# A change to a kernel

A Trainium2 kernel in raw Bass. Each change is traced through the code before it is run; then its result is given, and at the end why.

## The inputs

From the reference program:

~~~python
D_MODEL = 2048
BATCH = 1
SEQ = 256
DEPTH = 1
HEAD_DIM = 64
SWA_Q_HEADS = D_MODEL // (2 * HEAD_DIM)
SWA_KV_HEADS = max(1, SWA_Q_HEADS // 8)
SWA_GROUP = SWA_Q_HEADS // SWA_KV_HEADS
SWA_WINDOW = 128
SWA_BLOCK = 128
MOBA_HEADS = D_MODEL // (2 * HEAD_DIM)
MOBA_BLOCK = 256
MOBA_TOPK = 3
MOBA_Q_CHUNK = 32
N_HEADS = SWA_Q_HEADS + MOBA_HEADS
D_SWA = SWA_Q_HEADS * HEAD_DIM
D_SWA_KV = SWA_KV_HEADS * HEAD_DIM
D_MOBA = MOBA_HEADS * HEAD_DIM
D_MIX = D_SWA + D_MOBA
D_QKV = D_SWA + 2 * D_SWA_KV + 3 * D_MOBA
SPLIT_POINTS = [D_SWA, D_SWA + D_SWA_KV, D_SWA + 2 * D_SWA_KV,
                D_SWA + 2 * D_SWA_KV + D_MOBA, D_SWA + 2 * D_SWA_KV + 2 * D_MOBA]
REL_BUCKETS = 32
REL_MAX_DISTANCE = 2048
N_GROUPS = 4
EXPERTS_PER_GROUP = 8
N_EXPERTS = N_GROUPS * EXPERTS_PER_GROUP
D_EXPERT = 512
EXPERT_TOPK = 2
EPS = 1e-6
NEG = -1e30
SCALE = 1.0 / math.sqrt(HEAD_DIM)
kernel_name = 'hybrid_swa_sink_moba_hmoe_adaln'
_drawn_inputs = setup_inputs
def setup_inputs(seed: int = 0) -> dict:
    key = jax.random.key(seed)
    ks = jax.random.split(key, 20)
    def nrm(k, shape, scale):
        return jax.random.normal(k, shape, jnp.float32) * scale
    d = D_MODEL
    return {
        'x': nrm(ks[0], (BATCH, SEQ, d), 1.0),
        'c': nrm(ks[1], (BATCH, d), 1.0),
        'rel_bias': nrm(ks[2], (REL_BUCKETS, N_HEADS), 0.5),
        'w_ada': nrm(ks[3], (DEPTH, d, 6 * d), 0.5 * d ** -0.5),
        'b_ada': nrm(ks[4], (DEPTH, 6 * d), 0.1),
        'norm1_g': 1.0 + nrm(ks[5], (DEPTH, d), 0.02),
        'norm2_g': 1.0 + nrm(ks[6], (DEPTH, d), 0.02),
        'w_qkv': nrm(ks[7], (DEPTH, d, D_QKV), d ** -0.5),
        'attn_sinks': nrm(ks[8], (DEPTH, SWA_Q_HEADS), 0.5),
        'swa_out_g': 1.0 + nrm(ks[9], (DEPTH, D_SWA), 0.02),
        'moba_out_g': 1.0 + nrm(ks[10], (DEPTH, D_MOBA), 0.02),
        'w_o': nrm(ks[11], (DEPTH, D_MIX, d), D_MIX ** -0.5),
        'w_group': nrm(ks[12], (DEPTH, d, N_GROUPS), d ** -0.5),
        'b_group': nrm(ks[13], (DEPTH, N_GROUPS), 0.01),
        'w_expert_router': nrm(ks[14], (DEPTH, d, N_EXPERTS), d ** -0.5),
        'b_expert_router': nrm(ks[15], (DEPTH, N_EXPERTS), 0.01),
        'w_gate': nrm(ks[16], (DEPTH, N_EXPERTS, d, D_EXPERT), d ** -0.5),
        'w_up': nrm(ks[17], (DEPTH, N_EXPERTS, d, D_EXPERT), d ** -0.5),
        'w_down': nrm(ks[18], (DEPTH, N_EXPERTS, D_EXPERT, d), D_EXPERT ** -0.5),
        'final_g': 1.0 + nrm(ks[19], (d,), 0.02),
    }
def setup_inputs(seed=0):
    import zlib
    import numpy as np
    out = dict(_drawn_inputs(seed))
    spreads = {}
    factors = {'norm1_g': 6.597,
     'norm2_g': 4.979,
     'attn_sinks': 8.0,
     'swa_out_g': 8.0,
     'moba_out_g': 8.0,
     'b_group': 8.0,
     'b_expert_router': 27.238,
     'final_g': 8.372}
    for name, (base, spread) in spreads.items():
        noise = np.random.default_rng([zlib.crc32(name.encode()), seed]).standard_normal(out[name].shape)
        drawn = base * np.exp(spread * noise) if base else spread * noise
        out[name] = __import__('jax').numpy.asarray(drawn.astype(out[name].dtype))
    for name, factor in factors.items():
        out[name] = (out[name] * factor).astype(out[name].dtype)
    return out
~~~

## The kernel

This version passes the check below. Parts that the changes do not touch are left out, as marked.

~~~python
import math
from contextlib import ExitStack
import numpy as np
import concourse.bass as bass
from concourse import mybir
F32 = mybir.dt.float32
I32 = mybir.dt.int32
ALU = mybir.AluOpType
ACT = mybir.ActivationFunctionType
AX = mybir.AxisListType
P = 128
D = 2048
T = 256
H = T // P
KT = D // P
HD = 64
NHA, NHB = 16, 16
NH = NHA + NHB
KVA = 2
# ... lines 20 to 23 left out
E = G * EPG
FE = 512
NR = G + E
SLOTS = 64
# ... lines 28 to 31 left out
RING = 8
SLOT = 4096
CW = 256
QT = 4
QC = QT * P
# ... lines 37 to 39 left out
HALF = D // 2
# ... lines 41 to 43 left out
def rel_bucket(dist):
    n = np.maximum(dist, 0)
    exact = BUCKETS // 2
    nf = np.maximum(n, 1).astype(np.float32)
    large = exact + (np.log(nf / np.float32(exact)) / np.float32(math.log(MAX_DIST / exact))
                     * np.float32(BUCKETS - exact)).astype(np.int32)
    return np.where(n < exact, n, np.minimum(large, BUCKETS - 1))
# ... lines 51 to 56 left out
C_ID, C_TRI, C_ONE = 0, P, 2 * P
C_IOTA = 3 * P
C_DG = C_IOTA + SLOTS
C_DE = C_DG + G
C_REV = C_DE + EPG
C_N = C_REV + P
PAIRS = 2 * T
ROUNDS = T // SLOTS
def constants():
    c = np.zeros((P, C_N + PAIRS), np.float32)
    c[:, C_ID:C_ID + P] = np.eye(P)
# ... lines 68 to 74 stand in the diff
    dist = 255 - np.arange(UL)
    line = np.zeros((BUCKETS, 2 * UL), np.float32)
    line[rel_bucket(dist), np.arange(UL)] = -1.0 * (dist >= 0)
    bad = np.zeros((NH, UL), np.float32)
    bad[:NHA, (dist < 0) | (dist >= WINDOW)] = -NEG
# ... lines 80 to 95 left out
ROW_NO = {row: n + 1 for n, row in enumerate(ROWS)}
# ... lines 97 to 154 left out
def layer_kernel(nc, x, c, rel_bias, w_ada, b_ada, norm1_g, norm2_g, w_qkv, attn_sinks, swa_out_g,
# ... lines 156 to 169 left out
    with ExitStack() as ctx:
        def sb(name, n, dt=F32):
            return ctx.enter_context(nc.sbuf_tensor(name, [P, n], dt))
        def sem(name):
            return ctx.enter_context(nc.semaphore(name))
# ... lines 175 to 178 left out
        W = sb("W", 7424)
# ... lines 180 to 183 left out
        idr = sb("idr", H * P)
        sm = sb("sm", 665)
        ovi = sb("ovi", 1, I32)
        base_i = sb("base_i", ROUNDS * E, I32)
        PS = ctx.enter_context(nc.psum_tensor("PS", [P, 8, 512], F32))
# ... lines 189 to 196 left out
        x1 = r3[:, :].rearrange("p (h n) -> p h n", h=H)
        acc = x1
        hTc = r12[:, 0:KT * PAIRS].rearrange("p (k n) -> p k n", n=PAIRS)
# ... lines 200 to 209 left out
        sums = [W[:, 4864:4864 + T], W[:, 1024:1024 + T]]
        rowsA, rowsB = W[:, 6400:6400 + T], W[:, 6400 + T:6400 + 2 * T]
        line = W[0:NH, o:o + 2 * UL]
        relb = W[0:BUCKETS, o + 2 * UL:o + 2 * UL + NH]
        u_sb = W[0:NH, o + 2 * UL + NH:o + 3 * UL + NH]
        vrow = W[:, 4736:4864]
        wr = W[:, 3328:3328 + KT * NR].rearrange("p (t n) -> p t n", n=NR)
        wrA = W[:, 1280:1280 + KT * HD].rearrange("p (t n) -> p t n", n=HD)
        pick = W[:, 2924:2924 + NR]
        wrB = W[:, 4480:4480 + KT * NR]
        lgT = W[:, 5056:5056 + T]
        abT = W[0:2 * KT, 2688:2688 + P]
        rb, rbs, bw = (W[:, 2816 + NR * i:2816 + NR * (i + 1)] for i in range(3))
        sqt = W[:, 0:4 * T].rearrange("p (b t) -> p b t", t=T)
        sqsum = gysq[:, 2 * T:3 * T]
        RT0 = 2304
        yd = W[:, 0:D]
        EQ = W[:, 2048:2560].rearrange("p (h n) -> p h n", h=H)
        selg = W[:, 3584:4096].rearrange("p (h n) -> p h n", h=H)
        selT = W[:, 4096:4352]
        ex, hid = [W[:, 4352 + T * i:4352 + T * (i + 1)] for i in range(2)]
        hidT = W[:, 5120:5376].rearrange("p (b n) -> p b n", b=2)
        g2b = W[:, 5376:5376 + D]
        junk = W[:, 0:D]
# ... lines 234 to 241 stand in the diff
        ones = cst[:, C_ONE:C_ONE + P]
        iota = cst[:, C_IOTA:C_IOTA + SLOTS]
        at = [0]
        def small(n):
            at[0] += n
            assert at[0] <= 665
            return sm[:, at[0] - n:at[0]]
        ssum, rstd = small(H), small(H)
# ... lines 250 to 252 left out
        A1, B1, B2, A2 = small(KT), small(KT), small(KT), small(KT)
# ... lines 254 to 256 left out
        nmx, psum_, rden = (small(NH * 2).rearrange("p (h t) -> p h t", t=2) for _ in range(3))
        esink = small(NHA * 2).rearrange("p (h t) -> p h t", t=2)
        part = small(H * 4).rearrange("p (h c) -> p h c", h=H)
        posx, gatex = (small(H * (E + 4)).rearrange("p (h e) -> p h e", h=H) for _ in range(2))
        posm, gates = posx[:, :, 0:E], gatex[:, :, 0:E]
        rt_at = [RT0]
        def rt(*dims):
            n = int(np.prod(dims))
            v = W[:, rt_at[0]:rt_at[0] + n]
            rt_at[0] += n
            names = "abc"[:len(dims)]
            if len(dims) == 1:
                return v
            spec = "p (" + " ".join(names) + ") -> p " + " ".join(names)
            return v.rearrange(spec, **dict(zip(names, dims)))
# ... lines 272 to 278 stand in the diff
        x_in, cst_in, small_in, line_in = sem("x_in"), sem("cst_in"), sem("small_in"), sem("line_in")
        c_in, vrow_in, vec_ps, qb_ps = (sem(n) for n in ("c_in", "vrow_in", "vec_ps", "qb_ps"))
        landed = [sem(f"landed{s}") for s in range(RING)]
        pe_chunk = sem("pe_chunk")
        ab_ok, rows_ok, sum_ps, sum_ok = sem("ab_ok"), sem("rows_ok"), sem("sum_ps"), sem("sum_ok")
        tx_ps, xT_ok, wo_ps, x1T_ok, sqx_ok, sqs_ok = (sem(n) for n in ("tx_ps", "xT_ok", "wo_ps", "x1T_ok", "sqx_ok", "sqs_ok"))
        ss_ps, wrA_ok, bw_ok, bw_ps, ab2_ok, ab2_ps, abT_ok, ab_out, ab2_in = (
            sem(n) for n in ("ss_ps", "wrA_ok", "bw_ok", "bw_ps", "ab2_ok", "ab2_ps", "abT_ok", "ab_out", "ab2_in"))
        tk_ps, x1_ok, brow_in, bias_ok, fin_ps, fin_ok, ynA_ok, ynB_ok = (
            sem(n) for n in ("tk_ps", "x1_ok", "brow_in", "bias_ok", "fin_ps", "fin_ok", "ynA_ok", "ynB_ok"))
        u_ps, u_ok, u_out = sem("u_ps"), sem("u_ok"), sem("u_out")
        ss_ok, ms_ok, rt_ok, id_ok = sem("ss_ok"), sem("ms_ok"), sem("rt_ok"), sem("id_ok")
        tr_ps, tr_act, tr_dve = sem("tr_ps"), sem("tr_act"), sem("tr_dve")
        aff_act, aff_dve = sem("aff_act"), sem("aff_dve")
        silu_e, silu_c = sem("silu_e"), sem("silu_c")
        qkv_ok, kv_ps, kv_ok = sem("qkv_ok"), sem("kv_ps"), sem("kv_ok")
        s_ps, lg_ok, p_ok, ysq_ok = sem("s_ps"), sem("lg_ok"), sem("p_ok"), sem("ysq_ok")
        pn_ok, pt_ps, pt_ok, y_ps, y_ok, sq_ok, yss_ps = (sem("pn_ok"), sem("pt_ps"), sem("pt_ok"), sem("y_ps"),
                                                          sem("y_ok"), sem("sq_ok"), sem("yss_ps"))
        yms_ok, yrt_ok = sem("yms_ok"), sem("yrt_ok")
        rw_in, wr_pad = sem("rw_in"), sem("wr_pad")
        rl_ps, rl_ok, rt_ps, pos_ps, mem_ok, ge_in, ge_ok, e2_in, e2_ok = (
            sem("rl_ps"), sem("rl_ok"), sem("rt_ps"), sem("pos_ps"), sem("mem_ok"), sem("ge_in"),
# ... lines 302 to 308 stand in the diff
            sem("cnt_ps"), sem("cnt_ok"), sem("base_ps"), sem("base_ok"), sem("gat_ok"), sem("win_ok"),
            sem("pairs_in"), sem("pad_ok"), sem("shift_ok"))
        fg_in = sem("fg_in")
        f_ms, f_rt, f_r, o_ok, o_out = (sem("f_ms"), sem("f_rt"),
                                                    sem("f_r"), sem("o_ok"), sem("o_out"))
        v_ch, a_ch = sem("v_ch"), sem("a_ch")
        def on_ring(eng, kind, i):
            s, _, value = number[kind, i]
# ... lines 317 to 320 left out
            def link(ins):
                n[0] += 1
                ins.then_inc(s, 1)
                eng.wait_ge(s, n[0])
# ... lines 325 to 341 left out
        def _(sp):
            sp.dma_start(cT, c[0].rearrange("(p t) -> p t", t=KT)).then_inc(c_in, 16)
            sp.dma_start(cst[:, :], cst_d[:, 0:C_N]).then_inc(cst_in, 16)
# ... lines 345 to 353 left out
            def read_by(sp, who, value):
                sp.wait_ge({"pe": pe_chunk, "qkv": qb_ps, "rows": rows_ok, "bias": lg_ok, "x": tx_ps, "wo": wo_ps, "kv": kv_ps}[who], value)
            def load(s, turn, dst, src):
                if turn > 1:
                    read_by(sp, *held[s][turn - 2])
                sp.dma_start(dst, src).then_inc(landed[s], 16)
# ... lines 360 to 365 left out
            def expert_load(m):
# ... lines 367 to 371 left out
                dst, src = expert_chunk(4 * (m // 24) + i, k, (S0 + m) % RING)
                sp.dma_start(dst, src).then_inc(landed[(S0 + m) % RING], 16)
            for kind, i, s, _, _ in order:
# ... lines 375 to 380 left out
                if kind == "rows" and i[0] < QT:
                    q, k = i
                    rows4 = here.rearrange("p (t a n) -> p t a n", t=4, a=2)
                    for a in (SH1, SC1):
                        n0 = a * D + q * QC
                        load(s, turn if a == SH1 else 1, rows4[:, :, a], ada_v[:, 4 * k:4 * k + 4, n0:n0 + QC])
                elif kind == "rows":
                    u, k = i
                    pt_, half = HALVES[u - QT]
                    n0 = pt_ * D + half * HALF
# ... lines 391 to 405 left out
                else:
                    g, half = i
                    if g:
                        n0 = 512 * g + CW * half
# ... lines 410 to 421 left out
            with sp.If(n_over > 0):
                sp.wait_ge(fg_in, 16)
                with sp.Fori(1, ROUNDS) as r:
                    with sp.Fori(0, E // 4) as g:
                        for m in range(24):
                            sp.wait_ge(pe_chunk, PE0 + EXP_CHUNKS * E * r + 24 * g + m - RING + 1)
                            i, k = GROUP[m]
                            dst, src = expert_chunk(bass.ds(4 * g + i, 1), k, (S0 + m) % RING)
                            sp.dma_start(dst, src).then_inc(landed[(S0 + m) % RING], 16)
                sp.wait_ge(pe_chunk, PE0 + ROUNDS * EXP_CHUNKS * E)
                final_gain()
            for k in range(2 * H):
                h, n0 = k // 2, k % 2 * (D // 2)
                sp.wait_ge(o_ok, k + 1)
                sp.dma_start(out_v[:, h, n0:n0 + D // 2], acc[:, h, n0:n0 + D // 2]).then_inc(o_out, 16)
            sp.wait_ge(o_out, 16 * 2 * H)
        @block.gpsimd
        def _(pool):
# ... lines 440 to 442 left out
            nc.gpsimd.memset(r12[:, KT * PAIRS:KT * PAIRS + SLOTS], 0.0).then_inc(pad_ok, 1)
# ... lines 444 to 454 left out
            for b in range(KT):
                add_square(b)
            pool.wait_ge(y_ok, NH // 2)
            pool.wait_ge(pt_ok, NH)
# ... lines 459 to 464 stand in the diff
            pool.dma_start(rb[:, G:NR], bass.AP(b_router.tensor, b_router.offset, [[0, P], [1, E]])).then_inc(rw_in, 16)
            pool.wait_ge(yss_ps, 2)
            pool.dma_start(iota_pairs, cst_d[:, C_N:C_N + PAIRS]).then_inc(pairs_in, 16)
            pool.wait_ge(abT_ok, 1)
# ... lines 469 to 471 left out
            for i in range(2):
                pool.dma_start(BA2[:, KT * i:KT * (i + 1)], flat[i].rearrange("(p t) -> p t", t=KT)).then_inc(ab2_in, 16)
            def windows(r, g):
                for i in range(4):
                    first = pool.value_load(base_i[0:1, bass.ds(E * r + 4 * g + i, 1)], min_val=0, max_val=PAIRS)
                    free = GU_END[i - 2] if i > 1 else GU_END[i + 2] - 24
                    pool.wait_ge(pe_chunk, PE0 + EXP_CHUNKS * E * r + 24 * g + free)
                    span = bass.AP(hTc.tensor, hTc.offset + first, [list(hTc.ap[0]), [PAIRS, KT], [1, SLOTS]])
                    nc.gpsimd.tensor_copy(hE[i % 2], span).then_inc(win_ok, 1)
            pool.wait_ge(pad_ok, 3)
# ... lines 482 to 490 stand in the diff
                with pool.Fori(1, ROUNDS) as r:
                    with pool.Fori(0, E // 4) as g:
                        windows(r, g)
        @block.scalar
        def _(act):
            A = nc.scalar
            act.wait_ge(c_in, 16)
            A.activation(cE, cT, ACT.Exp, scale=-1.0).then_inc(silu_e, 1)
            act.wait_ge(x_in, 16)
            for h in range(H):
                if h:
                    act.wait_ge(ss_ok, h)
                A.activation(junk, x0[:, h, :], ACT.Square, accum_out=ssum[:, h:h + 1]).then_inc(ss_ok, 1)
            act.wait_ge(ms_ok, 1)
            A.activation(rstd, rstd, ACT.Sqrt).then_inc(rt_ok, 1)
            for i in range(0, KT // 2, 2):
                act.wait_ge(tr_ps, i + 1)
                A.activation(hT[:, 2 * i:2 * i + 2, :], PS[:, i % 4, :].rearrange("p (k t) -> p k t", k=2),
                             ACT.Copy).then_inc(tr_act, 1)
            def affine(q):
# ... lines 511 to 514 left out
                for t in (QT * q, QT * q + 2):
                    A.activation(hT[:, t, :], hT[:, t, :], ACT.Identity, scale=A1[:, t:t + 1],
                                 bias=B1[:, t:t + 1]).then_inc(aff_act, 1)
            affine(0)
            for k in range(4):
                if k == 3:
                    affine(1)
                for b in range(4):
# ... lines 523 to 525 left out
                    if k < 2:
                        A.activation(query(k, b), backwards(ps), ACT.Copy, scale=-SCALE).then_inc(qkv_ok, 1)
                    elif k == 2:
                        act.wait_ge(pad_ok, 3)
                        A.activation(own_half(b, 0), half_rows(ps, 0), ACT.Copy)
                        A.activation(own_half(b, 1), half_rows(ps, 1), ACT.Copy).then_inc(qkv_ok, 1)
                    else:
                        A.activation(value(b), ps, ACT.Copy).then_inc(qkv_ok, 1)
# ... lines 534 to 541 left out
            A.activation(v_sb[:, :, 0:P], ps[:, T:2 * T].rearrange("p (h n) -> p h n", h=H), ACT.Copy).then_inc(kv_ok, 1)
# ... lines 543 to 552 left out
            def pt_evac(h):
# ... lines 554 to 556 left out
                A.activation(PT[:, h % 4, :], PS[:, 2 + h % 2, 0:384], ACT.Copy).then_inc(pt_ok, 1)
            def squares(b):
                act.wait_ge(y_ok, b + 1)
                i, n = divmod(b, KT // 2)
                if n == 0:
                    A.activation(ysq[:, i * T:(i + 1) * T], yT[:, b, :], ACT.Square).then_inc(sq_ok, 1)
                else:
                    if b >= 3:
                        act.wait_ge(ysq_ok, b - 2 - (b - 2) // (KT // 2))
                    A.activation(sq[:, b % 2 * T:(b % 2 + 1) * T], yT[:, b, :], ACT.Square).then_inc(sq_ok, 1)
# ... lines 567 to 571 left out
            for h in range(NH + 7):
# ... lines 573 to 578 left out
                if h == NH - 1:
                    act.wait_ge(yms_ok, 1)
                    A.activation(rowsA, rowsA, ACT.Sqrt).then_inc(yrt_ok, 1)
# ... lines 582 to 586 left out
            A.activation(rowsB, rowsB, ACT.Sqrt).then_inc(yrt_ok, 1)
            for n in range(KT):
                act.wait_ge(x1T_ok, n + 1)
                if n == 0:
                    A.activation(sqsum, x1T[:, n, :], ACT.Square).then_inc(sqx_ok, 1)
                else:
                    if n >= 5:
                        act.wait_ge(sqs_ok, n - 4)
                    A.activation(sqt[:, n % 4, :], x1T[:, n, :], ACT.Square).then_inc(sqx_ok, 1)
            act.wait_ge(ab2_ps, 1)
            A.activation(abT, PS[0:2 * KT, 5, 0:P], ACT.Copy).then_inc(abT_ok, 1)
            act.wait_ge(rl_ps, 1)
            A.activation(lgT, PS[:, 4, 0:T], ACT.Copy).then_inc(rl_ok, 1)
            act.wait_ge(ms_ok, 2)
            A.activation(rstd, rstd, ACT.Sqrt).then_inc(rt_ok, 1)
            A.activation(dmy, dmy, ACT.Exp)
            def tokens_evac(i):
                h, n0 = i // 4, i % 4 * 512
                act.wait_ge(tk_ps, i + 1)
                A.activation(x1[:, h, n0:n0 + 512], PS[:, i % 4, :], ACT.Copy).then_inc(x1_ok, 1)
# ... lines 607 to 609 left out
            A.activation(R_ge, R_ge, ACT.Exp).then_inc(ge_ok, 1)
            tokens_evac(3)
            tokens_evac(4)
            act.wait_ge(e2_in, 1)
            A.activation(R_e2, R_e2, ACT.Exp).then_inc(e2_ok, 1)
# ... lines 615 to 626 stand in the diff
                A.activation(g2b[:, 512 * b:512 * b + 512], PS[:, 4 + b, :], ACT.Copy).then_inc(fin_ok, 1)
# ... lines 628 to 634 stand in the diff
                        act.wait_ge(hid_ok, 4 * q + i)
                    A.activation(ex, PS[:, i % 2, 0:T], ACT.Exp, scale=-1.0).then_inc(ex_ok, 1)
                def hidT_evac(i):
                    act.wait_ge(hd_ps, 4 * q + i + 1)
                    A.activation(hidT, PS[:, 3, 0:T].rearrange("p (b n) -> p b n", b=2), ACT.Copy).then_inc(hidT_ok, 1)
                exp_gate(0)
                selT_evac(2 * q)
                exp_gate(1)
                hidT_evac(0)
# ... lines 644 to 653 stand in the diff
            with act.If(n_over > 0):
                with act.Fori(1, ROUNDS) as r:
                    with act.Fori(0, E // 4) as g:
                        expert_group(E // 4 * r + g)
                act.wait_ge(acc_ok, 4 * E * ROUNDS + 1)
            A.activation(dmy, dmy, ACT.Sqrt)
            for h in range(H):
                for ch in range(4):
                    act.wait_ge(acc_ok, 8 * (E // 2 - 1) + 4 * h + ch + 2)
                    A.activation(sqr, acc[:, h, 512 * ch:512 * ch + 512], ACT.Square,
                                 accum_out=part[:, h, ch:ch + 1]).then_inc(f_ms, 1)
                    act.wait_ge(f_ms, 4 * h + ch + 1)
            for h in range(H):
                act.wait_ge(f_rt, h + 1)
                A.activation(rstd[:, h:h + 1], rstd[:, h:h + 1], ACT.Sqrt).then_inc(f_r, 1)
        @block.vector
        def _(dve):
            V = nc.vector
            link = chain(dve, v_ch)
            def mean_sq(dst, src, n):
                link(V.tensor_scalar(dst, src, 1.0 / n, EPS, ALU.mult, ALU.add))
# ... lines 675 to 677 left out
            V.tensor_tensor(cT, cT, cE, ALU.mult).then_inc(silu_c, 1)
# ... lines 679 to 681 left out
            def row():
                u, t = ROWS[row_at[0]]
                w = on_ring(dve, "rows", (u, t // 4)).rearrange("p (t n) -> p t n", t=4)[:, t % 4]
                total = acc_of[u in IN_LOW]
                if t == 0:
                    if u in BUFFER_BEFORE:
                        dve.wait_ge(sum_ps, SUM_NO[BUFFER_BEFORE[u]])
                    ins = V.tensor_scalar(total, w, cT[:, 0:1], None, ALU.mult)
                else:
                    dve.wait_ge(rows_ok, ROW_NO[u, t - 1])
                    ins = V.scalar_tensor_tensor(total, w, cT[:, t:t + 1], total, ALU.mult, ALU.add)
                ins.then_inc(rows_ok, 1)
                row_at[0] += 1
            def shift_scale(q):
# ... lines 696 to 701 left out
                V.tensor_tensor(A1[:, ts], A1[:, ts], g1T[:, ts], ALU.mult).then_inc(ab_ok, 1)
# ... lines 703 to 709 left out
            def columns(j):
                pt_, half = HALVES[j]
                n = SUM_NO[half_part(j)]
                dst = {G1: g1c, SC2: A2n, SH2: B2n}[pt_][:, 8 * half:8 * half + 8]
# ... lines 714 to 736 left out
            V.tensor_scalar(rstd, ssum, 1.0 / D, EPS, ALU.mult, ALU.add).then_inc(ms_ok, 1)
# ... lines 738 to 742 left out
            for h in range(H):
                V.tensor_scalar(idr[:, h * P:(h + 1) * P], ident, rstd[:, h:h + 1], None, ALU.mult).then_inc(id_ok, 1)
# ... lines 745 to 788 left out
            def normalise(h):
# ... lines 790 to 795 left out
                V.tensor_scalar(Lh[:, T:384], Lh[:, T:384], rden[:, h, 1:2], None, ALU.mult).then_inc(pn_ok, 1)
# ... lines 797 to 799 left out
            def normal_y(b, scale, ok):
                V.scalar_tensor_tensor(yT[:, b, :], yT[:, b, :], goT[:, b:b + 1], scale, ALU.mult, ALU.mult).then_inc(ok, 1)
            for h in range(NH + 6):
                if h == NH - 1:
                    dve.wait_ge(yss_ps, 1)
                    V.tensor_scalar(rowsA, PS[:, 6, 0:T], 1.0 / (NHA * HD), EPS, ALU.mult, ALU.add).then_inc(yms_ok, 1)
# ... lines 806 to 818 left out
            V.tensor_scalar(rowsB, PS[:, 6, T:2 * T], 1.0 / (NHA * HD), EPS, ALU.mult, ALU.add).then_inc(yms_ok, 1)
# ... lines 820 to 833 left out
            for n in range(KT):
# ... lines 835 to 842 left out
                if n == 6:
                    columns(3)
                    dve.wait_ge(rw_in, 64)
                    V.tensor_tensor(wrA[:, :, 0:NR], wr, A2n.unsqueeze(2).to_broadcast([P, KT, NR]), ALU.mult).then_inc(wrA_ok, 1)
                if n == 10:
                    columns(4)
                if n == 14:
# ... lines 850 to 852 left out
                    V.reduce_sum(bw, wrB.rearrange("p (e t) -> p e t", t=KT), axis=AX.X).then_inc(bw_ok, 1)
# ... lines 854 to 857 left out
            V.tensor_scalar(rstd, PS[:, 7, 0:H], 1.0 / D, EPS, ALU.mult, ALU.add).then_inc(ms_ok, 1)
# ... lines 859 to 873 left out
            V.tensor_tensor(R_ge, grp, R_gm.unsqueeze(2).to_broadcast([P, H, G]), ALU.subtract).then_inc(ge_in, 1)
# ... lines 875 to 880 left out
            link(V.scalar_tensor_tensor(R_in2, R_o1, -HIGH, R_in, ALU.mult, ALU.add))
            first_largest(R_o2, R_in2, desc, EPG, R_v2, R_t8)
            V.tensor_tensor(R_e2, R_v2, R_v1, ALU.subtract).then_inc(e2_in, 1)
            link(V.tensor_tensor(R_t8, R_o1, R_o2, ALU.add))
            def by_group(dst, val):
                for h in range(H):
                    ins = V.tensor_tensor(dst[:, h].rearrange("p (g e) -> p g e", g=G),
                                          R_goh[:, h].unsqueeze(2).to_broadcast([P, G, EPG]),
                                          val[:, h].unsqueeze(1).to_broadcast([P, G, EPG]), ALU.mult)
                return ins
            by_group(R_mem, R_t8).then_inc(mem_ok, 1)
            dve.wait_ge(ge_ok, 1)
            link(V.reduce_sum(R_gm, R_ge, axis=AX.X))
# ... lines 894 to 897 left out
            link(V.tensor_tensor(R_w1, R_w1, R_gm, ALU.mult))
            link(V.tensor_tensor(R_e2, R_e2, R_w1, ALU.mult))
            link(V.tensor_tensor(R_o1, R_o1, R_w1.unsqueeze(2).to_broadcast([P, H, EPG]), ALU.mult))
            link(V.tensor_tensor(R_o2, R_o2, R_e2.unsqueeze(2).to_broadcast([P, H, EPG]), ALU.mult))
# ... lines 902 to 926 stand in the diff
                for h in range(H):
                    pos4 = posx[:, h, bass.ds(4 * g, 4)].unsqueeze(2).to_broadcast(shape)
                    V.tensor_tensor(EQ[:, h].rearrange("p (e s) -> p e s", e=4), pos4,
                                    iota.unsqueeze(1).to_broadcast(shape), ALU.is_equal).then_inc(eq_ok, 1)
                dve.wait_ge(eq_ok, 2 * n + 2)
                for h in range(H):
                    gt4 = gatex[:, h, bass.ds(4 * g, 4)].unsqueeze(2).to_broadcast(shape)
                    V.tensor_tensor(selg[:, h].rearrange("p (e s) -> p e s", e=4),
                                    EQ[:, h].rearrange("p (e s) -> p e s", e=4), gt4, ALU.mult).then_inc(sel_ok, 1)
# ... lines 936 to 941 left out
            def silu_up(g, i):
# ... lines 943 to 947 left out
                V.tensor_tensor(ex, ex, PS[:, i % 2, 0:T], ALU.mult).then_inc(silu_st, 1)
# ... lines 949 to 951 left out
                V.tensor_tensor(hid, ex, PS[:, i % 2, T:2 * T], ALU.mult).then_inc(hid_ok, 1)
            def result(g, i):
                dve.wait_ge(pe_chunk, PE0 + 24 * g + DN_END[i])
                bank = 0 if i == 3 else 4
                ydv = yd.rearrange("p (i q n) -> p i q n", i=2, q=2)
                g2v = g2b.rearrange("p (i q n) -> p i q n", i=2, q=2)
                for q in range(2):
# ... lines 959 to 977 stand in the diff
            V.tensor_tensor(g2b[0:1, :], g2b[0:1, :], brow, ALU.add).then_inc(bias_ok, 1)
            build_sel(0, 0)
            dve.wait_ge(fin_ok, 4)
            def expert_group(g, q, n):
                silu_up(q, 0)
                silu_up(q, 1)
                result(q, 0)
                silu_up(q, 2)
                result(q, 1)
                acc_add(2 * q)
                silu_up(q, 3)
                result(q, 2)
                dve.wait_ge(st_ps, 2 * q + 2)
                build_sel(g + 1, n + 1)
                result(q, 3)
                acc_add(2 * q + 1)
            with dve.Fori(0, E // 4) as g:
                expert_group(g, g, g)
            n_over = dve.value_load(ovi[0:1, 0:1], min_val=0, max_val=1)
            with dve.If(n_over > 0):
                with dve.Fori(1, ROUNDS) as r:
                    V.tensor_scalar(posx, posx, -float(SLOTS), None, ALU.add).then_inc(shift_ok, 1)
# ... lines 1000 to 1005 left out
            for h in range(H):
                dve.wait_ge(f_ms, 4 * h + 4)
                link(V.reduce_sum(ssum[:, h:h + 1], part[:, h, 0:4], axis=AX.X))
                V.tensor_scalar(rstd[:, h:h + 1], ssum[:, h:h + 1], 1.0 / D, EPS, ALU.mult, ALU.add).then_inc(f_rt, 1)
            for h in range(H):
                dve.wait_ge(f_r, h + 1)
                link(V.reciprocal(rstd[:, h:h + 1], rstd[:, h:h + 1]))
                for n0 in (0, D // 2):
                    a = acc[:, h, n0:n0 + D // 2]
                    V.scalar_tensor_tensor(a, a, rstd[:, h:h + 1], fgb[:, n0:n0 + D // 2], ALU.mult, ALU.mult).then_inc(o_ok, 1)
        @block.tensor
        def _(pe):
            mm = nc.tensor.matmul
            pe.wait_ge(line_in, 32)
            mm(PS[0:NH, 7, 0:UL], relb, line[:, 0:UL], start=True, stop=True).then_inc(u_ps, 1)
# ... lines 1021 to 1037 left out
            mm(PS[:, 5, 0:8 * KT], vrow, ident, start=True, stop=True).then_inc(vec_ps, 1)
# ... lines 1039 to 1067 left out
            def scores(h):
# ... lines 1069 to 1076 left out
                mm(PS[:, h % 2, T:384], qT[:, h // 2, 0:P], k[:, 0:P], start=True, stop=True).then_inc(s_ps, 1)
            for q in range(QT):
                pe.wait_ge(aff_act, 2 * q + 2)
                pe.wait_ge(aff_dve, 2 * q + 2)
                for k in range(4):
# ... lines 1082 to 1090 left out
                    for b in range(4):
# ... lines 1092 to 1102 left out
                        else:
                            h, n0 = b // 2, b % 2 * 512
# ... lines 1105 to 1119 left out
            def values(b):
# ... lines 1121 to 1123 left out
                for (q0, pk, half, st, sp_) in ((P, 0, 0, True, False), (P, 1, 1, False, True), (0, 2, 0, True, True)):
                    for r in range(2):
                        h = 2 * b + r
                        n0 = (h // (NHA // KVA)) * HD if h < NHA else KVA * HD + (h - NHA) * HD
# ... lines 1128 to 1142 left out
            def square_sum(i):
                pe.wait_ge(sq_ok, KT // 2 * i + 1)
                pe.wait_ge(ysq_ok, (KT // 2 - 1) * (i + 1))
                mm(PS[:, 6, i * T:(i + 1) * T], ones, ysq[:, i * T:(i + 1) * T], start=True, stop=True).then_inc(yss_ps, 1)
# ... lines 1147 to 1199 left out
            mm(PS[:, 6, 0:NR], ones, bw, start=True, stop=True).then_inc(bw_ps, 1)
# ... lines 1201 to 1205 left out
            for h in range(H):
                last = mm(PS[:, 7, h:h + 1], sqsum[:, h * P:(h + 1) * P], ones[:, 0:1], start=True, stop=True)
# ... lines 1208 to 1217 left out
            for h in range(H):
                last = mm(PS[:, 5, h * NR:(h + 1) * NR], lgT[:, h * P:(h + 1) * P], pick, start=True, stop=True)
# ... lines 1220 to 1223 left out
            pe.wait_ge(mem_ok, 1)
            mm(PS[0:E, 6, 0:P], R_mem[:, 0], ones, start=True, stop=False)
            mm(PS[0:E, 6, 0:P], R_mem[:, 1], ones, start=False, stop=True).then_inc(cnt_ps, 1)
            mm(PS[:, 7, 0:E], tri, R_mem[:, 0], start=True, stop=True)
            mm(PS[:, 7, E:3 * E], ones, R_mem[:, 0].unsqueeze(1).to_broadcast([P, H, E]), start=True, stop=False)
# ... lines 1229 to 1240 stand in the diff
                gather(t, 0)
            pe.wait_ge(gat_ok, 2)
# ... lines 1243 to 1251 stand in the diff
                return s
            def scatter(p):
                pe.wait_ge(selT_ok, p + 1)
                pe.wait_ge(yd_ok, 4 * p + 4)
                for k in range(8):
                    h, ch = k // 4, k % 4
                    pe.wait_ge(acc_ok, 8 * p + max(1, k))
                    mm(PS[:, 6 + k % 2, :], selT[:, h * P:(h + 1) * P], yd[:, 512 * ch:512 * ch + 512],
                       start=True, stop=True).then_inc(sc_ps, 1)
            def sel_transpose(p, pi):
                for h in range(H):
# ... lines 1263 to 1276 stand in the diff
                            last = mm(PS[64 * j:64 * j + 64, 0, :].rearrange("p (m n) -> p m n", m=2),
                                      hTc[:, k, 0:SLOTS], w[:, :, t, 256 * j:256 * j + 256],
                                      start=(k == 0), stop=(k == KT - 1))
                    last.then_inc(pe_chunk, 2)
            def gate_up(g, i):
                pe.wait_ge(win_ok, 4 * g + i + 1)
                for half in range(2):
                    s = chunk_at(g, GU_AT[i] + 2 * half)
                    chunk_at(g, GU_AT[i] + 2 * half + 1)
                    w = ring[:, s * SLOT:(s + 2) * SLOT].rearrange("p (m t n) -> p m t n", m=2, n=FE)
                    for t in range(KT // 2):
                        k = half * (KT // 2) + t
                        for j in range(2):
                            last = mm(PS[64 * j:64 * j + 64, i % 2, :].rearrange("p (m n) -> p m n", m=2),
# ... lines 1291 to 1297 stand in the diff
                        last = nc.tensor.transpose(PS[:, 3, b * P:(b + 1) * P], hid[:, b * P:(b + 1) * P], ident)
                    last.then_inc(hd_ps, 1)
                def down(i):
                    pe.wait_ge(hidT_ok, 4 * g + i + 1)
                    bank = 0 if i == 3 else 4
                    if i == 0:
                        pe.wait_ge(fin_ok, 4)
                    if i == 1:
                        pe.wait_ge(yd_ok, 8 * g + 2)
                    for j in range(2):
                        w = slot(chunk_at(g, DN_AT[i] + j)).rearrange("p (b n) -> p b n", b=2)
                        for b in range(2):
                            for i2 in range(2):
                                for q in range(2):
                                    ch = 2 * i2 + q
                                    last = mm(PS[64 * q:64 * q + 64, bank + i2, :], hidT[:, b, 64 * j:64 * j + 64],
                                              w[:, b, 512 * ch:512 * ch + 512], start=(j + b == 0), stop=(j + b == 2))
                        last.then_inc(pe_chunk, 1)
                pe.wait_ge(sel_ok, 2 * n + 2)
                sel_transpose(2 * g, 0)
                gate_up(g, 1)
                hid_transpose(0)
                down(0)
                gate_up(g, 2)
# ... lines 1322 to 1327 stand in the diff
                down(2)
                hid_transpose(3)
                down(3)
                scatter(2 * g + 1)
            first_gate_up()
            pe.wait_ge(bias_ok, 1)
# ... lines 1334 to 1340 stand in the diff
            pe.wait_ge(routed, 1)
            n_over = pe.value_load(ovi[0:1, 0:1], min_val=0, max_val=1)
            with pe.If(n_over > 0):
                with pe.Fori(1, ROUNDS) as r:
                    gate_up(E // 4 * r, 0)
                    with pe.Fori(0, E // 4 - 1) as g:
                        expert_group(E // 4 * r + g, (E // 4 + 1) * r + g)
                        gate_up(E // 4 * r + g + 1, 0)
                    expert_group(E // 4 * r + E // 4 - 1, (E // 4 + 1) * r + E // 4 - 1)
# ... lines 1350 to 1370 left out
~~~

## The check

Each version is built for the chip and then run in the instruction-level simulator with its race detector on. The run must end, and the outputs must be finite and agree with the reference within bounds. A version can fail by a data race, a semaphore race, a deadlock, NaN or inf, wrong values, a read of memory that it has not written, or a refusal by the build. The simulator fills memory that was never written with NaN and refuses most reads of bytes that still belong to an earlier tile.

## Change 1, to the kernel above

~~~diff
--- before.py
+++ after.py
@@ -68,7 +68,7 @@
     c[:, C_TRI:C_TRI + P] = np.triu(np.ones((P, P)), 1)
     c[:, C_ONE:C_ONE + P] = 1.0
     c[:, C_IOTA:C_IOTA + SLOTS] = np.arange(SLOTS)
-    c[:, C_N:C_N + PAIRS] = np.arange(PAIRS)
+    c[:, C_N:C_N + PAIRS] = np.arange(PAIRS) + 1
     c[:, C_DG:C_DG + G] = np.arange(G, 0, -1)
     c[:, C_DE:C_DE + EPG] = np.arange(EPG, 0, -1)
     c[:, C_REV:C_REV + P] = np.eye(P)[::-1]
@@ -234,8 +234,14 @@
         hE = [v.rearrange("p (k n) -> p k n", n=SLOTS) for v in (gysq[:, :], W[:, 2560:3584])]
         iota_pairs = gysq[:, 0:PAIRS]
         brow = W[0:1, 0:D]
-        selc = W[:, 0:2 * PAIRS].rearrange("p (h n) -> p h n", h=H)
+        selc = [W[:, T * h:T * (h + 1)] for h in range(H)]
+        selr = [W[:, 4864:4864 + T], idr[:, :]]
         cntT = W[0:E, 2 * PAIRS:2 * PAIRS + P]
+        moreT = W[0:E, 2 * PAIRS + P:2 * PAIRS + 2 * P]
+        heads = W[0:E, 2960:2960 + 4 * E]
+        limit = W[0:E, 4032:4033]
+        memp = W[:, 3088:3088 + 2 * H * E].rearrange("p (h a e) -> p h a e", h=H, a=2)
+        dstp = W[:, 3904:3904 + 2 * H * E].rearrange("p (h a e) -> p h a e", h=H, a=2)
         ident = cst[:, C_ID:C_ID + P]
         rev = cst[:, C_REV:C_REV + P]
         tri = cst[:, C_TRI:C_TRI + P]
@@ -272,7 +278,7 @@
         R_lg, R_goh, R_t4, R_ge, R_x = rt(H, NR), rt(H, G), rt(H, G), rt(H, G), rt(H, G, EPG)
         R_in, R_in2, R_o1, R_o2, R_t8 = (rt(H, EPG) for _ in range(5))
         R_gm, R_v1, R_v2, R_m, R_e2, R_w1 = (rt(H) for _ in range(6))
-        R_mem, R_dst = rt(H, E), rt(H, E)
+        R_mem = rt(H, E)
         R_d1, R_d2 = rt(H), rt(H)
         FG = (S0 + EXP_CHUNKS * E - RING) % RING
         fgb, sqr = slot(FG)[:, 0:D], r12[:, 0:512]
@@ -302,7 +308,7 @@
             sem("ge_ok"), sem("e2_in"), sem("e2_ok"))
         routed = sem("routed")
         eq_ok, sel_ok = sem("eq_ok"), sem("sel_ok")
-        ga_ps, hg_act, hg_dve = sem("ga_ps"), sem("hg_act"), sem("hg_dve")
+        ga_ps, hg_act, heads_ok, rest_ok = sem("ga_ps"), sem("hg_act"), sem("heads_ok"), sem("rest_ok")
         ex_ok, silu_st, hid_ok, hd_ps, hidT_ok = sem("ex_ok"), sem("silu_st"), sem("hid_ok"), sem("hd_ps"), sem("hidT_ok")
         st_ps, selT_ok, yd_ok, sc_ps, acc_ok = sem("st_ps"), sem("selT_ok"), sem("yd_ok"), sem("sc_ps"), sem("acc_ok")
         cnt_ps, cnt_ok, base_ps, base_ok, gat_ok, win_ok, pairs_in, pad_ok, shift_ok = (
@@ -459,6 +465,11 @@
             pool.wait_ge(y_ps, NH // 2)
             nc.gpsimd.memset(wrA[:, :, NR:HD], 0.0).then_inc(wr_pad, 1)
             nc.gpsimd.tensor_tensor(pick, ident[:, 0:NR], ident[:, HD:HD + NR], ALU.add).then_inc(wr_pad, 1)
+            nc.gpsimd.tensor_copy(heads[:, 0:E], tri[0:E, 0:E]).then_inc(heads_ok, 1)
+            nc.gpsimd.tensor_copy(heads[:, E:2 * E], ones[0:E, 0:E]).then_inc(heads_ok, 1)
+            nc.gpsimd.tensor_scalar(heads[:, 2 * E:3 * E], tri[0:E, 0:E], -1.0, None, ALU.mult).then_inc(heads_ok, 1)
+            nc.gpsimd.tensor_tensor(heads[:, 3 * E:4 * E], tri[0:E, 0:E], ones[0:E, 0:E], ALU.subtract).then_inc(heads_ok, 1)
+            nc.gpsimd.memset(limit, -float(SLOTS)).then_inc(heads_ok, 1)
             pool.dma_start(wr[:, :, 0:G], w_group[0].rearrange("(t p) n -> p t n", p=P)).then_inc(rw_in, 16)
             pool.dma_start(wr[:, :, G:NR], w_router[0].rearrange("(t p) n -> p t n", p=P)).then_inc(rw_in, 16)
             pool.dma_start(rb[:, 0:G], bass.AP(b_group.tensor, b_group.offset, [[0, P], [1, G]])).then_inc(rw_in, 16)
@@ -482,9 +493,11 @@
             pool.wait_ge(base_ok, ROUNDS)
             pool.wait_ge(ga_ps, KT)
             pool.dma_start(brow, b_ada[0:1, G2 * D:(G2 + 1) * D]).then_inc(brow_in, 16)
-            pool.wait_ge(hg_act, KT // 2)
-            pool.wait_ge(hg_dve, KT // 2)
-            with pool.Fori(0, E // 4) as g:
+            pool.wait_ge(rest_ok, H)
+            pool.wait_ge(hg_act, KT)
+            windows(0, 0)
+            pool.wait_ge(hg_act, 2 * KT)
+            with pool.Fori(1, E // 4) as g:
                 windows(0, g)
             n_over = pool.value_load(ovi[0:1, 0:1], min_val=0, max_val=1)
             with pool.If(n_over > 0):
@@ -615,12 +628,14 @@
             tokens_evac(5)
             act.wait_ge(cnt_ps, 1)
             A.activation(cntT, PS[0:E, 6, 0:P], ACT.Copy).then_inc(cnt_ok, 1)
+            act.wait_ge(heads_ok, 5)
+            A.activation(moreT, PS[0:E, 6, 0:P], ACT.Relu, bias=limit).then_inc(cnt_ok, 1)
             tokens_evac(6)
             tokens_evac(7)
             act.wait_ge(ab2_in, 32)
-            for t in range(0, KT, 2):
+            for t in range(KT):
                 act.wait_ge(ga_ps, t + 1)
-                A.activation(hTc[:, t, :], PS[:, t % 4, :], ACT.Identity, scale=A2[:, t:t + 1],
+                A.activation(hTc[:, t, 0:T], PS[:, t % 4, 0:T], ACT.Identity, scale=A2[:, t:t + 1],
                              bias=B2[:, t:t + 1]).then_inc(hg_act, 1)
             act.wait_ge(fin_ps, 1)
             for b in range(4):
@@ -628,7 +643,7 @@
             def selT_evac(p):
                 act.wait_ge(st_ps, p + 1)
                 A.activation(selT, PS[:, 2, 0:T], ACT.Copy).then_inc(selT_ok, 1)
-            def expert_group(q):
+            def expert_group(q, rest=False):
                 def exp_gate(i):
                     act.wait_ge(pe_chunk, PE0 + 24 * q + GU_END[i])
                     if i:
@@ -644,10 +659,16 @@
                 exp_gate(2)
                 hidT_evac(1)
                 hidT_evac(2)
+                if rest:
+                    for t in range(KT):
+                        act.wait_ge(ga_ps, KT + t // 2 * 2 + 2)
+                        A.activation(hTc[:, t, T:PAIRS], PS[:, 6 + t // 2 % 2, t % 2 * T:t % 2 * T + T], ACT.Identity,
+                                     scale=A2[:, t:t + 1], bias=B2[:, t:t + 1]).then_inc(hg_act, 1)
                 exp_gate(3)
                 selT_evac(2 * q + 1)
                 hidT_evac(3)
-            with act.Fori(0, E // 4) as g:
+            expert_group(0, rest=True)
+            with act.Fori(1, E // 4) as g:
                 expert_group(g)
             act.wait_ge(routed, 1)
             n_over = act.value_load(ovi[0:1, 0:1], min_val=0, max_val=1)
@@ -902,25 +923,38 @@
             link(V.tensor_tensor(R_o1, R_o1, R_o2, ALU.add))
             link(by_group(gates, R_o1))
             dve.wait_ge(pos_ps, 1)
-            link(V.scalar_tensor_tensor(posm, PS[:, 7, 0:H * E].rearrange("p (h e) -> p h e", h=H), 1.0, R_mem,
+            near, far = dstp[:, :, 0], dstp[:, :, 1]
+            link(V.scalar_tensor_tensor(near, PS[:, 7, 0:H * E].rearrange("p (h e) -> p h e", h=H), 1.0, R_mem,
                                         ALU.add, ALU.mult))
-            link(V.tensor_scalar(posm, posm, -1.0, None, ALU.add))
+            link(V.tensor_scalar(memp[:, :, 1], near, float(SLOTS + 1), None, ALU.is_ge))
+            link(V.tensor_tensor(memp[:, :, 0], R_mem, memp[:, :, 1], ALU.subtract))
+            link(V.tensor_scalar(far, near, -float(SLOTS), None, ALU.add))
+            link(V.tensor_scalar(posm, near, -1.0, None, ALU.add))
+            dve.wait_ge(base_ps, 1)
+            first = PS[:, 5, 0:2 * E]
+            both = [v.rearrange("p h a e -> p h (a e)") for v in (dstp, memp)]
+            link(V.tensor_tensor(both[0], both[0], first.unsqueeze(1).to_broadcast([P, H, 2 * E]), ALU.add))
+            link(V.tensor_tensor(both[0], both[0], both[1], ALU.mult))
+            link(V.reduce_max(R_d1, both[0], axis=AX.X))
+            link(V.reduce_sum(R_d2, both[0], axis=AX.X))
+            link(V.tensor_tensor(R_d2, R_d2, R_d1, ALU.subtract))
+            dve.wait_ge(pairs_in, 16)
+            def choose(dst, n0, h, ok):
+                pairs = iota_pairs[:, n0:n0 + T]
+                link(V.tensor_scalar(dst, pairs, R_d1[:, h:h + 1], None, ALU.is_equal))
+                link(V.scalar_tensor_tensor(dst, pairs, R_d2[:, h:h + 1], dst, ALU.is_equal, ALU.max))
+                V.tensor_scalar(dst, dst, rstd[:, h:h + 1], None, ALU.mult).then_inc(ok, 1)
+            for h in range(H):
+                choose(selc[h], 0, h, gat_ok)
+            for h in range(H):
+                choose(selr[h], T, h, rest_ok)
             link(V.reduce_max(R_m[:, 0:1], PS[:, 7, H * E:(H + 1) * E], axis=AX.X))
             link(V.tensor_scalar(R_m[:, 1:2], R_m[:, 0:1], float(SLOTS), None, ALU.is_gt))
             V.tensor_copy(ovi[:, :], R_m[:, 1:2]).then_inc(routed, 1)
             dve.sem_inc(acc_ok, 1)
-            dve.wait_ge(base_ps, 1)
-            first = PS[:, 5, 0:E]
-            link(V.tensor_tensor(R_dst, posm, first.unsqueeze(1).to_broadcast([P, H, E]), ALU.add))
-            link(V.tensor_tensor(R_dst, R_dst, R_mem, ALU.mult))
-            link(V.reduce_max(R_d1, R_dst, axis=AX.X))
-            link(V.reduce_sum(R_d2, R_dst, axis=AX.X))
-            link(V.tensor_tensor(R_d2, R_d2, R_d1, ALU.subtract))
-            dve.wait_ge(pairs_in, 16)
-            for h in range(H):
-                link(V.tensor_scalar(selc[:, h], iota_pairs, R_d1[:, h:h + 1], None, ALU.is_equal))
-                link(V.scalar_tensor_tensor(selc[:, h], iota_pairs, R_d2[:, h:h + 1], selc[:, h], ALU.is_equal, ALU.max))
-                V.tensor_scalar(selc[:, h], selc[:, h], rstd[:, h:h + 1], None, ALU.mult).then_inc(gat_ok, 1)
+            for r in range(ROUNDS):
+                V.tensor_scalar(base_i[:, E * r:E * (r + 1)], first[:, 0:E] if r == 0 else first[:, E:2 * E],
+                                float(SLOTS * max(r - 1, 0)), float(PAIRS), ALU.add, ALU.min).then_inc(base_ok, 1)
             dve.wait_ge(routed, 1)
             def build_sel(g, n):
                 shape = [P, 4, SLOTS]
@@ -959,19 +993,8 @@
                     rows = slice(64 * q, 64 * q + 64)
                     V.tensor_tensor(ydv[64 * (i % 2):64 * (i % 2) + 64, :, q, :], PS[rows, bank:bank + 2, :],
                                     g2v[rows, :, q, :], ALU.mult).then_inc(yd_ok, 1)
-            dve.wait_ge(ab2_in, 32)
-            for t in range(1, KT, 2):
-                dve.wait_ge(ga_ps, t + 1)
-                V.tensor_scalar(hTc[:, t, :], PS[:, t % 4, :], A2[:, t:t + 1], B2[:, t:t + 1], ALU.mult,
-                                ALU.add).then_inc(hg_dve, 1)
-                if t < KT - 1:
-                    row()
-                    row()
-            for r in range(ROUNDS):
-                V.tensor_scalar(base_i[:, E * r:E * (r + 1)], first, float(SLOTS * r), float(PAIRS), ALU.add,
-                                ALU.min).then_inc(base_ok, 1)
-            row()
-            row()
+            for _ in range(KT):
+                row()
             assert row_at[0] == len(ROWS)
             dve.wait_ge(rows_ok, len(ROWS))
             dve.wait_ge(brow_in, 16)
@@ -1229,12 +1252,15 @@
             mm(PS[:, 7, E:2 * E], tri, R_mem[:, 1], start=False, stop=False)
             mm(PS[:, 7, 2 * E:3 * E], ones, R_mem[:, 1], start=False, stop=True).then_inc(pos_ps, 1)
             pe.wait_ge(cnt_ok, 1)
-            mm(PS[:, 5, 0:E], cntT, tri[0:E, 0:E], start=True, stop=True).then_inc(base_ps, 1)
+            pe.wait_ge(heads_ok, 5)
+            mm(PS[:, 5, 0:2 * E], cntT, heads[:, 0:2 * E], start=True, stop=False)
+            pe.wait_ge(cnt_ok, 2)
+            mm(PS[:, 5, 0:2 * E], moreT, heads[:, 2 * E:4 * E], start=False, stop=True).then_inc(base_ps, 1)
             turn_tokens(6)
             turn_tokens(7)
             pe.wait_ge(x1_ok, KT // 2)
             def gather(t, h):
-                return mm(PS[:, t % 4, :], x1[:, h, t::KT], selc[:, h], start=(h == 0), stop=(h == H - 1))
+                return mm(PS[:, t % 4, 0:T], x1[:, h, t::KT], selc[h], start=(h == 0), stop=(h == H - 1))
             keep_warm(4, 3)
             pe.wait_ge(gat_ok, 1)
             for t in range(4):
@@ -1243,9 +1269,18 @@
             for t in range(4):
                 gather(t, 1).then_inc(ga_ps, 1)
             for t in range(4, KT):
-                pe.wait_ge((hg_act, hg_dve)[t % 2], t // 2 - 1)
+                pe.wait_ge(hg_act, t - 3)
                 gather(t, 0)
                 gather(t, 1).then_inc(ga_ps, 1)
+            def gather_rest():
+                pe.wait_ge(rest_ok, H)
+                for t in range(KT):
+                    if t >= 4 and t % 2 == 0:
+                        pe.wait_ge(hg_act, KT + t - 2)
+                    for h in range(H):
+                        last = mm(PS[:, 6 + t // 2 % 2, t % 2 * T:t % 2 * T + T], x1[:, h, t::KT], selr[h],
+                                  start=(h == 0), stop=(h == H - 1))
+                    last.then_inc(ga_ps, 1)
             def chunk_at(g, m):
                 s = (S0 + m) % RING
                 pe.wait_ge(landed[s], BEFORE[s] + 16 * (1 + (S0 + m) // RING) + 48 * g)
@@ -1263,14 +1298,14 @@
                     last = nc.tensor.transpose(PS[:, 2, h * P:(h + 1) * P], selg[:, h, pi * P:(pi + 1) * P], ident)
                 last.then_inc(st_ps, 1)
             def first_gate_up():
-                pe.wait_ge(hg_act, KT // 2 - 1)
+                pe.wait_ge(hg_act, KT - 3)
                 for half in range(2):
                     s = chunk_at(0, GU_AT[0] + 2 * half)
                     chunk_at(0, GU_AT[0] + 2 * half + 1)
                     w = ring[:, s * SLOT:(s + 2) * SLOT].rearrange("p (m t n) -> p m t n", m=2, n=FE)
                     for t in range(KT // 2):
                         k = half * (KT // 2) + t
-                        pe.wait_ge((hg_act, hg_dve)[k % 2], k // 2 + 1)
+                        pe.wait_ge(hg_act, k + 1)
                         if k == KT - 1:
                             pe.wait_ge(win_ok, 1)
                         for j in range(2):
@@ -1291,7 +1326,7 @@
                                       hE[i % 2][:, k], w[:, :, t, 256 * j:256 * j + 256],
                                       start=(k == 0), stop=(k == KT - 1))
                     last.then_inc(pe_chunk, 2)
-            def expert_group(g, n):
+            def expert_group(g, n, rest=False):
                 def hid_transpose(i):
                     pe.wait_ge(hid_ok, 4 * g + i + 1)
                     for b in range(2):
@@ -1322,6 +1357,8 @@
                 hid_transpose(1)
                 down(1)
                 hid_transpose(2)
+                if rest:
+                    gather_rest()
                 scatter(2 * g)
                 gate_up(g, 3)
                 sel_transpose(2 * g + 1, 1)
@@ -1334,7 +1371,9 @@
             for b in range(4):
                 last = mm(PS[:, 4 + b, :], ones, g2b[:, 512 * b:512 * b + 512], start=True, stop=True)
             last.then_inc(fin_ps, 1)
-            with pe.Fori(0, E // 4 - 1) as g:
+            expert_group(0, 0, rest=True)
+            gate_up(1, 0)
+            with pe.Fori(1, E // 4 - 1) as g:
                 expert_group(g, g)
                 gate_up(g + 1, 0)
             expert_group(E // 4 - 1, E // 4 - 1)
~~~

### Trace

1. Hunks in order.
- constants: pair numbers become 1..512.
- views: `selc` (W 0:512), `selr` (W 4864:5120 and `idr`), `moreT` (W 1152:1280), `heads` (W 2960:3088), `limit` (W 4032), `memp` (W 3088:3216), `dstp` (W 3904:4032).
- `R_dst` is dropped. `hg_dve` is dropped; `heads_ok` and `rest_ok` are new.
- Pool: five writes of `heads`/`limit`; `windows(0, 0)` is peeled, and later groups wait for `hg_act` 32.
- ACT: Relu into `moreT`; all 16 first-half evacuations go to ACT; group 0 evacuates the second half from banks 6 and 7.
- DVE: split positions, `choose`, `base_i` built earlier; `hTc` writes removed and rows gathered in one loop.
- PE: two-matmul base in bank 5; `gather` 256 wide in banks 0-3; `gather_rest` in banks 6/7; group 0 peeled with `rest=True`.

2. Base arithmetic. `tri` is strictly upper, so `cntT` times `tri` gives the pairs before expert e, and `moreT` times `-tri` removes their overflow beyond 64. The far half is total count plus `moreT` times (`tri`-`ones`): all heads, plus the overflow before e. `base_i` for r=0 takes the near half, r=1 the far half plus 0, r=2 plus 64. This matches `float(SLOTS * max(r - 1, 0))`.

3. Pair numbers. `near` is position+1, or 0 for a nonmember. A 65th member has `near`=65, so `memp[:, :, 1]`=1 and `far`=1. Adding the base gives a 1-based number, which matches the `+ 1` in the constants. Max and sum-minus-max give the two pairs of a token. `posm = near - 1` keeps -1 for nonmembers. The values agree.

4. Do the new W buffers collide? rt scratch starts at 2304: 160 + 80 + 12 + 64 words put `R_d1` and `R_d2` at 2620:2624, inside `hE[1]` (2560:3584), as `memp` and `heads` are. Pool writes `hE[1]` only after `pool.wait_ge(rest_ok, H)`, which follows every `choose`. `R_m` is at 2550, below 2560, and `build_sel` overwrites it after `dve.wait_ge(routed, 1)`. `dstp` ends at 4032, where `limit` starts. `wr` ends at 3904. `selr[0]` lies between `hid` (ends 4864) and `hidT` (starts 5120); `lgT` and `wrB` were read before routing. What occupied 2960:3088 and 4032 during attention is in left-out lines, as is `acc_of`.

5. Operands of `heads` and `moreT`. `heads` is [32, 64] per matmul and `cntT`, `moreT` are [32, 128], so the output is 128 partitions by 64 columns of bank 5. The first has `start=True`, the second `start=False`, so it accumulates. PE waits for `heads_ok` 5 and `cnt_ok` 2. ACT waits for `heads_ok` 5 before reading `limit`. Pool touches SBUF only. These are legal.

6. First-half gather. For t=4, bank 0 needs t=0 evacuated: `pe.wait_ge(hg_act, t - 3)` is 1. For t=15 it is 12, which is t=11 in bank 3. `first_gate_up` writes bank 0, last held by t=12; its wait is 13. Correct. Bank 1 (t=13) and bank 2 (t=14) are covered, since k=15 waits for `hg_act` 16.

7. Does `windows(0, 0)` read columns not written yet? The bases of experts 0..3 are at most 0, 64, 128, 192, so each 64-wide span ends by 256. It waits for `hg_act` 16. Later groups wait for 32. `iota_pairs` shares `gysq` with `hE[0]`, and `rest_ok` closes that. `brow` over `selc` is held by `ga_ps` KT.

8. Can group 0 deadlock? PE issues `hid_transpose(2)` before `gather_rest`. ACT does `hidT_evac(2)` and then the rest. PE at t=4 waits for `hg_act` 18; ACT at t=0 waits for `ga_ps` 18, after t=0 and t=1. At t=14 PE waits for 28, which is t=11 evacuated. Pool's windows for group 0 do not need 32. No cycle here.

9. `gather_rest` on banks 6/7, start. These banks held the `g2b` broadcast, read by ACT. `down(0)` has `pe.wait_ge(fin_ok, 4)` earlier. t=1's `start=True` clears bits of bank 6 after t=0's group is complete, so nothing is lost. `x1` aliases `acc`, but the first `acc_add` needs a scatter issued after these gathers.

10. `gather_rest`, end. t=12,13 land in bank 6 and t=14,15 in bank 7. The last PE wait is at t=14: `hg_act` >= 28, so t=12..15 may all be unread. The next call is `scatter(2 * g)`, p=0, whose k=0 writes `PS[:, 6 + k % 2, :]`, the whole of bank 6. What holds it back until ACT has read t=12 and t=13?

11. The waits of `scatter(0)`:
- `selT_ok` >= 1: given by `selT_evac(0)`, which ACT issues before the rest evacuations.
- `yd_ok` >= 4: given by `result(0)` and `result(1)`. They need `pe_chunk` at `DN_END[1]`, before `gather_rest`; their `silu_up(2)` needs `exp_gate(2)`, also ahead of the rest.
- `acc_ok` >= max(1, 0) = 1 for k=0 and again 1 for k=1: given by `dve.sem_inc(acc_ok, 1)` during routing.

None depends on `hg_act` 29..32. So k=0 may write bank 6 while ACT reads t=12 or 13, and k=1 may write bank 7 while ACT reads t=14 or 15. `hg_act` 32 is waited for only by Pool, which gates group 1's windows, long after.

12. Is timing kind? PE needs only four 256-column matmuls between `ga_ps` 30 and the scatter, while ACT has four activations of roughly 186 + 0.833·256 ns each to do. The scatter arrives while evacuations are pending. The Trainium skill's PSUM page says a TensorE write and a ScalarE read in one bank and quadrant collide as a hardware error, with no arbitration. If the write lands first, `hTc` columns 256:512 of k-tiles 12..15 are also wrong.

13. Remaining places. After the peeled group, `gate_up(1, 0)` and the loop from 1 to E//4-2 keep the old sequence. Semaphore counts of `ga_ps` (32) and `hg_act` (32) are each raised by one engine, and `gat_ok` still reaches 2 before PE reads `selc[1]`.

14. Weighing: arithmetic, space and first-half ordering hold. The fault met first is the missing order between ACT's last four second-half evacuations and PE's `scatter(0)` in banks 6 and 7. No printed wait supplies it on any schedule, so the race detector should report it before values are compared. The forecast is a data race on PSUM.

Verdict before the run: it fails with a data race (chance of passing: 5 in 100).

### Result

The version failed with a data race.

~~~text
PsumBankConflict: PSUM bank conflict (core 0): Activation READ(PS) and the earlier PE WRITE(PS) both use PSUM bank 6, partitions 0-31, and nothing orders them: the earlier instruction is PE instruction #1407 and engine Activation is only synchronized with PE instructions through #1402.
Prior Instruction I-5609 :  PE Matmult wait:S[acc_ok]>=1 out=[dt.float32@PS_set+3072:[[4096, 128], [1, 512]]] in=[dt.float32@W_set:[[7424, 128], [1, 512]], dt.float32@W_set+4096:[[7424, 128], [1, 128]]] start_tensor_calc=True stop_tensor_calc=True tile_size=(128, 128) tile_position=(0, 0)  update:S[sc_ps]++1
Current Instruction I-1677 : ACT Activation wait:S[ga_ps]>=30 out=[dt.float32@r12_set+6400:[[8256, 128], [1, 256]]] in=[dt.float32@PS_set+3072:[[4096, 128], [1, 256]], dt.float32@sm_set+208:[[665, 128], [1, 1]], dt.float32@sm_set+224:[[665, 128], [1, 1]], 0] func=ActivationFunctionType.Identity  update:S[hg_act]++1
~~~

## Trying a fix

Steps 10 and 11 found it: PE #1407 is `scatter(0)` with k=0 (`acc_ok` >= 1) writing bank 6; the Activation with `ga_ps` >= 30 still reads t=12 there. PE needs `hg_act` 32 after `gather_rest`, which covers bank 7 as well.

~~~diff
--- before.py
+++ after.py
@@ -1282,4 +1282,5 @@
                                   start=(h == 0), stop=(h == H - 1))
                     last.then_inc(ga_ps, 1)
+                pe.wait_ge(hg_act, 2 * KT)
             def chunk_at(g, m):
                 s = (S0 + m) % RING
~~~

At `hg_act` 32 every second-half evacuation has completed, so neither bank 6 nor bank 7 is still being read when `scatter(0)` writes it. PE has by then raised `ga_ps` to 32 and issued `hid_transpose(2)`, which is all ACT needs to get there, so no cycle appears. The wait adds no space and no increment. The remaining risk is a later fault hidden by this one, chiefly in buffers whose earlier users stand in left-out lines. Chance of passing: 87 in 100.

The patched version passed the check.

The run confirms the order that the patch adds, with no deadlock; the patched version was not run on a chip. It cures the fault for both banks, though only bank 6 had been reported. It gives up the overlap of k=0 with the reads of t=14 and t=15: k=0 needs `hg_act` 30 and only k=1 needs 32, so two waits inside a group-0 scatter would also serve.

## Why change 1 failed

The deciding rule is the simulator's own: two engines on one PSUM bank and the same partitions need an order between them. The Trainium skill's PSUM page gives the chip's side: such an overlap spoils data as well as raising an error. Before the change no part of `hTc` passed through banks 6 and 7, and their `g2b` reads were closed by `fin_ok` 4 before any scatter.

The trace in hindsight. The forecast before the run was right: steps 10 and 11 decided it, and the patched version passes with the one wait added. That bank 7 had the same gap follows from the code; no message reported it.

Step 12 is false in one figure: "roughly 186 + 0.833·256 ns each". Scale and bias are both `[128,1]` pointer operands there, each adding about 93 ns, so the base is about 372 ns. The argument gets stronger.

Step 9 on `acc_add` and step 11 on `silu_up` rested on left-out lines. Step 4 left open who held the places of `heads` and `limit` earlier, and `acc_of`; the patched version keeps those placements, so the check finds no fault there.

To carry over. When a new producer and evacuation pair borrows PSUM banks that a later stage writes, check that the later stage's first write to each bank is ordered after the last evacuation from that bank, since reuse waits inside the loop can leave the final tiles uncovered.
